# A change to a kernel

A Trainium2 kernel in raw Bass. Each change is traced through the code before it is run; then its result is given, and at the end why.

## The inputs

From the reference program:

~~~python
D_MODEL = 1024
BATCH = 1
SEQ = 256
DEPTH = 2
GRID_W = 64
CTX_LEN = 256
MLA_HEADS = 8
QK_NOPE = 64
QK_ROPE = 32
V_DIM = 64
Q_LORA = 256
KV_LORA = 128
Q_BLOCK = 128
ROPE_BASE = 10000.0
ATTN_SCALE = (QK_NOPE + QK_ROPE) ** -0.5
ATTN_W = MLA_HEADS * V_DIM
POOL_WINDOWS = (2, 4, 8, 16)
POOL_GROUPS = 4
POOL_W = D_MODEL // 2
POOL_GC = POOL_W // POOL_GROUPS
IN_W = Q_LORA + KV_LORA + QK_ROPE + POOL_W
IN_SPLITS = (Q_LORA, Q_LORA + KV_LORA, Q_LORA + KV_LORA + QK_ROPE)
MIX_W = ATTN_W + POOL_W
FNET_GROUPS = 4
FNET_GC = D_MODEL // FNET_GROUPS
D_FF_DENSE = 2816
N_EXPERTS = 8
TOP_K = 2
D_FF_EXPERT = 3584
N_EVEN = (DEPTH + 1) // 2
N_ODD = DEPTH // 2
EPS = 1e-6
kernel_name = "hybrid_mla_pool_fnet_moe_prefix_dit"
_drawn_inputs = setup_inputs
def setup_inputs(seed: int = 0) -> dict:
    key = jax.random.key(seed)
    ks = iter(jax.random.split(key, 32))
    D = D_MODEL
    HQ = MLA_HEADS * (QK_NOPE + QK_ROPE)
    HKV = MLA_HEADS * (QK_NOPE + V_DIM)
    def nrm(shape, scale):
        return jax.random.normal(next(ks), shape, jnp.float32) * scale
    return {
        "x": nrm((BATCH, SEQ, D), 1.0),
        "c": nrm((BATCH, D), 1.0),
        "ctx": nrm((BATCH, CTX_LEN, D), 1.0),
        "c_ctx": nrm((D,), 1.0),
        "ada_w": nrm((DEPTH, D, 6 * D), 0.5 * D ** -0.5),
        "ada_b": nrm((DEPTH, 6 * D), 0.02),
        "norm_mix_g": 1.0 + nrm((DEPTH, D), 0.02),
        "norm_ffn_g": 1.0 + nrm((DEPTH, D), 0.02),
        "mix_in_w": nrm((N_EVEN, D, IN_W), D ** -0.5),
        "cq_norm_g": 1.0 + nrm((N_EVEN, Q_LORA), 0.02),
        "ckv_norm_g": 1.0 + nrm((N_EVEN, KV_LORA), 0.02),
        "w_uq": nrm((N_EVEN, Q_LORA, HQ), Q_LORA ** -0.5),
        "w_ukv": nrm((N_EVEN, KV_LORA, HKV), KV_LORA ** -0.5),
        "pool_w": nrm((N_EVEN, POOL_GROUPS, POOL_GC, POOL_GC), POOL_GC ** -0.5),
        "pool_scale": 1.0 + nrm((N_EVEN, POOL_W), 0.02),
        "mix_out_w": nrm((N_EVEN, MIX_W, D), MIX_W ** -0.5),
        "ffn_w1": nrm((N_EVEN, D, D_FF_DENSE), D ** -0.5),
        "ffn_w3": nrm((N_EVEN, D, D_FF_DENSE), D ** -0.5),
        "ffn_w2": nrm((N_EVEN, D_FF_DENSE, D), D_FF_DENSE ** -0.5),
        "fnet_out_w": nrm((N_ODD, D, D), D ** -0.5),
        "router_w": nrm((N_ODD, D, N_EXPERTS), D ** -0.5),
        "moe_w1": nrm((N_ODD, N_EXPERTS, D, D_FF_EXPERT), D ** -0.5),
        "moe_w3": nrm((N_ODD, N_EXPERTS, D, D_FF_EXPERT), D ** -0.5),
        "moe_w2": nrm((N_ODD, N_EXPERTS, D_FF_EXPERT, D), D_FF_EXPERT ** -0.5),
        "final_g": 1.0 + nrm((D,), 0.02),
    }
def setup_inputs(seed=0):
    import zlib
    import numpy as np
    out = dict(_drawn_inputs(seed))
    spreads = {}
    factors = {'ctx': 4.238,
     'norm_mix_g': 6.921,
     'norm_ffn_g': 4.216,
     'cq_norm_g': 8.0,
     'ckv_norm_g': 8.0,
     'pool_scale': 6.458,
     'final_g': 2.851}
    for name, (base, spread) in spreads.items():
        noise = np.random.default_rng([zlib.crc32(name.encode()), seed]).standard_normal(out[name].shape)
        drawn = base * np.exp(spread * noise) if base else spread * noise
        out[name] = __import__('jax').numpy.asarray(drawn.astype(out[name].dtype))
    for name, factor in factors.items():
        out[name] = (out[name] * factor).astype(out[name].dtype)
    return out
~~~

## The kernel

This version passes the check below. Parts that the changes do not touch are left out, as marked.

~~~python
import math
from contextlib import ExitStack
import numpy as np
import concourse.bass as bass
from concourse import mybir
F32 = mybir.dt.float32
F32R = mybir.dt.float32r
I32 = mybir.dt.int32
ALU = mybir.AluOpType
ACT = mybir.ActivationFunctionType
AX_X = mybir.AxisListType.X
P = 128
D = 1024
KD = D // P
T = 256
TC = 256
TA = T + TC
# ... lines 18 to 23 left out
GC = D // NG
# ... lines 25 to 34 left out
UNIT = KD * 512
# ... lines 36 to 38 left out
RING = PIECE_SLOTS * PIECE
SCRATCH = UNIT_SLOTS * UNIT
ADA_UNITS = 6 * D // 512
PARTS = 3
# ... lines 43 to 46 left out
PAD = 8
# ... lines 48 to 71 left out
    return order + [("w2", BLOCKS - 1, n) for n in range(2)]
DENSE = dense_pieces()
# ... lines 74 to 80 stand in the diff
        con[:a.shape[0], CON[name][0]:CON[name][1]] = a
    put("ident", np.eye(P))
# ... lines 83 to 104 left out
    for g, w in enumerate(WINDOWS):
# ... lines 106 to 116 left out
def build(nc, vec_d, con_d, rope_d, x_d, ctx_d, ada_d, mixa_d, mixb_d, attn_d, mixout_d, ffn_d,
          dft_d, fnet_d, router_d, moe_d, out_d):
    ctx = ExitStack()
    with ctx:
        def sb(name, cols, dt=F32):
            return ctx.enter_context(nc.sbuf_tensor(name, [P, cols], dt))
        def sem(name):
            return ctx.enter_context(nc.semaphore(name))
        ring = sb("ring", RING)
# ... lines 126 to 129 left out
        ada = sb("ada", 2 * 96)
        moda = sb("moda", 5 * KD)
        rstd = sb("rstd", TA)
        small = sb("small", 240)
# ... lines 134 to 137 left out
        def view(t, at, *dims):
            n = int(np.prod(dims))
            v = t[:, at:at + n]
            if len(dims) == 2:
                return v.rearrange("p (a b) -> p a b", a=dims[0])
            if len(dims) == 3:
                return v.rearrange("p (a b c) -> p a b c", a=dims[0], b=dims[1])
            return v
# ... lines 146 to 154 left out
        h_all = view(ring, scratch + 4096, KD, TA)
        values = view(ring, scratch + 4096, 4, HEADS * VD)
        probs = view(ring, scratch + 6144, 4, TA)
        ctxT = view(ring, scratch + 8192, KD, TC)
# ... lines 159 to 167 left out
        ada_rows = view(ring, scratch + 15872, 512)
        square_l = view(ring, scratch, KD, T)
        h = view(ring, scratch + 4096, KD, T)
        gate_tmp = view(ring, scratch + 6144, 2, 2, T)
        hidden_tmp = view(ring, scratch + 7168, 2, T)
# ... lines 173 to 195 left out
        h_in = [view(split, n * 4096, KD, TA) for n in range(2)]
# ... lines 197 to 206 left out
        vec_in, con_in, x_in, ctx_in = sem("vec_in"), sem("con_in"), sem("x_in"), sem("ctx_in")
# ... lines 208 to 213 left out
        rows_ready, rows_taken, ada_ready, ada_taken = (
            sem("rows_ready"), sem("rows_taken"), sem("ada_ready"), sem("ada_taken"))
        rows_zero = sem("rows_zero")
# ... lines 217 to 222 stand in the diff
        cq_taken, kv_taken = sem("cq_taken"), sem("kv_taken")
        lora_squared, lora_mean, lora_root, lora_ready = (
# ... lines 225 to 252 left out
        ada_done = sem("ada_done")
        dve_step, pool_step = sem("dve_step"), sem("pool_step")
        out_ready, stored = sem("out_ready"), sem("stored")
        units, first_unit = [], {}
        def add(name, src, cols):
            first_unit.setdefault(name, len(units))
            units.append((src, cols))
        def add_ada(part):
            for u in range(4):
                add(f"ada{part}_{u}", ada_d[part // PARTS, 4 * (part % PARTS) + u], UNIT)
        for part in range(1):
            add_ada(part)
        add("mixa", mixa_d, KD * 512)
        add("mixb", mixb_d, KD * 416)
        for part in (1, 2, 3):
            add_ada(part)
        for n in range(2):
            add("mixout", mixout_d[n], KD * 512)
# ... lines 271 to 293 stand in the diff
        last_slots = [unit_slot(len(units) - n) for n in (3, 2, 1)]
        SLOT_ORDER = [7, 10, 11, 12, 9, 13] + [2 * u + n for u in last_slots for n in range(2)] + [6, 8]
        assert sorted(SLOT_ORDER) == list(range(PIECE_SLOTS))
        PIECES_AFTER = {first_unit[f"ffn{n}"]: (q,) for q, n in enumerate((8, 10, 12, 14))}
# ... lines 298 to 304 left out
        for name, pieces in MIXER.items():
            first_piece[name] = len(mixer_pieces)
            mixer_pieces += [(u, k, cols, MIXER_AT[name] + 2048 * (n % MIXER_BUFFERS))
                             for n, (u, k, cols) in enumerate(pieces)]
        def mixer_source(m):
            u, k, cols, _ = mixer_pieces[m]
            return view(ring, unit_slot(u) * UNIT + k * cols, 2 * cols)
        def mixer_part(m, n):
            _, _, cols, at = mixer_pieces[m]
            return view(split, at + 1024 * n, 2 * cols)
        dft_at = unit_slot(first_unit["dft"]) * UNIT
        dft_rows = view(ring, dft_at + 4 * GC, 2, 2, T)
# ... lines 317 to 323 stand in the diff
        PREP_BY = ["act" if kind in ("q", "k", "v") else "dve" for kind, _ in PREP]
        NPREP = 6
        def prep_taken(eng, n):
            s = prep_act if PREP_BY[n] == "act" else prep_dve
            eng.wait_ge(s, sum(b == PREP_BY[n] for b in PREP_BY[:n + 1]))
# ... lines 329 to 335 left out
        def _(sp):
            def unit_load(n):
                src, cols = units[n]
                s = unit_slot(n)
                if n >= UNIT_SLOTS:
                    sp.wait_ge(unit_free[s], n // UNIT_SLOTS)
                sp.dma_start(ring[:, s * UNIT:s * UNIT + cols], src).then_inc(unit_in[s], 16)
            def slot_free(q):
                slot = SLOT_ORDER[q]
                if slot in (7, 10, 11, 12):
                    sp.wait_ge(mean_ready, 2)
# ... lines 347 to 353 stand in the diff
                    sp.wait_ge(mean_ready, 4)
                else:
                    sp.wait_ge(scratch_free, 1)
            sp.dma_start(vec[:, :], vec_d).then_inc(vec_in, 16)
            sp.dma_start(xT[:, :], x_d).then_inc(x_in, 16)
            sp.dma_start(con[:, :], con_d).then_inc(con_in, 16)
            sp.dma_start(ctxT, ctx_d).then_inc(ctx_in, 16)
            for n in range(first_unit["mixb"] + 1):
                unit_load(n)
            sp.dma_start(work[:, 0:3072], attn_d).then_inc(attn_in, 16)
            sp.dma_start(work[NOPE:QK, 5248:5760], rope_d).then_inc(rope_in, 16)
            sp.dma_start(view(work, 5760, KD * EXPERTS), router_d).then_inc(router_in, 16)
            for n in range(first_unit["mixb"] + 1, len(units)):
                unit_load(n)
                for q in PIECES_AFTER.get(n, ()):
                    slot_free(q)
                    sp.dma_start(landed(q), moe_d[0, q]).then_inc(piece_in[q], 16)
            def expert_loads(e, i, start=0):
                for q in range(start, PIECES):
                    if not isinstance(i, int):
                        sp.wait_ge(e_low, PIECES * i + (q - PIECE_SLOTS + 1))
                    elif q >= PIECE_SLOTS:
                        sp.wait_ge(e_low, q - PIECE_SLOTS + 1)
                    else:
                        slot_free(q)
                    sp.dma_start(landed(q), moe_d[e, q]).then_inc(piece_in[q % PIECE_SLOTS], 16)
            expert_loads(0, 0, start=6)
            with sp.Fori(1, EXPERTS) as e:
                expert_loads(e, e)
            sp.wait_ge(loops_ready, 1)
            rounds = sp.value_load(loops[0:1, 1:2], min_val=1, max_val=MAX_ROUNDS)
            with sp.If(rounds > 1):
# ... lines 386 to 394 stand in the diff
            def link(ins):
# ... lines 396 to 398 left out
            nc.gpsimd.memset(ada_rows, 0.0).then_inc(rows_zero, 1)
# ... lines 400 to 405 stand in the diff
            pool.wait_ge(con_in, 16)
            n2, n4, n8, n16 = PADDED - 1, PADDED - 3, PADDED - 7, PADDED - 15
            link(nc.gpsimd.tensor_tensor(pool1[:, :, 0:n2], pool0[:, :, 0:n2], pool0[:, :, 1:1 + n2], ALU.add))
            link(nc.gpsimd.tensor_tensor(pool2[:, 1:, 0:n4], pool1[:, 1:, 0:n4], pool1[:, 1:, 2:2 + n4], ALU.add))
            link(nc.gpsimd.tensor_tensor(pool1[:, 2:, 0:n8], pool2[:, 2:, 0:n8], pool2[:, 2:, 4:4 + n8], ALU.add))
            link(nc.gpsimd.tensor_tensor(pool2[:, 3:, 0:n16], pool1[:, 3:, 0:n16], pool1[:, 3:, 8:8 + n16], ALU.add))
            for g, w in enumerate(WINDOWS):
                at = (pool1 if g % 2 == 0 else pool2)[:, g, PAD - w // 2:PAD - w // 2 + T]
                link(nc.gpsimd.tensor_scalar(at, at, 1.0 / w, None, ALU.mult))
                for n, ends in enumerate((at[:, 0:PAD], at[:, T - PAD:T])):
                    fix = C("edge")[:, (2 * g + n) * PAD:(2 * g + n + 1) * PAD]
                    link(nc.gpsimd.tensor_tensor(ends, ends, fix, ALU.mult))
                nc.gpsimd.tensor_tensor(at, at, pool0[:, g, PAD:PAD + T], ALU.subtract).then_inc(pooled, 1)
        @block.scalar
        def _(act):
# ... lines 421 to 425 left out
            act.wait_ge(ctx_in, 16)
            nc.scalar.activation(square[:, :, T:TA], ctxT, ACT.Square).then_inc(squared, 1)
# ... lines 428 to 434 left out
            def root(stage, source):
                act.wait_ge(mean_ready, stage + 1)
                nc.scalar.activation(rstd[:, 0:source.shape[-1]], source, ACT.Sqrt, bias=C("eps")).then_inc(root_ready, 1)
            def shifts(done, target, halves):
                for k in range(KD):
                    for n, (lo, shift) in enumerate(halves):
                        act.wait_ge(scaled, done + k * len(halves) + n + 1)
                        nc.scalar.activation(target[:, k, lo:lo + T], target[:, k, lo:lo + T], ACT.Identity,
                                             bias=shift(k)).then_inc(h_ready, 1)
            def adac(layer, part, k, who=0):
                at = 96 * layer + 2 * (KD * part + k) + who
# ... lines 446 to 452 stand in the diff
                    ins = nc.scalar.activation(h_in[0][:, k, n * T:(n + 1) * T], h_all[:, k, n * T:(n + 1) * T], ACT.Identity,
                                               bias=adac(0, 0, k, n), scale=moda[:, n * KD + k:n * KD + k + 1])
# ... lines 455 to 469 left out
            nc.scalar.activation(rstd[:, 0:T], bank[0][:, 0:T], ACT.Sqrt, bias=C("eps"),
# ... lines 471 to 473 left out
            for n, (kind, p) in enumerate(PREP):
# ... lines 475 to 498 left out
            for n in range(len(ITEMS)):
# ... lines 500 to 504 left out
                nc.scalar.activation(probs[:, n % 4, :], bank[n % 3][:, :], ACT.Exp, bias=small[:, 32 + n:33 + n],
                                     scale=SCALE, accum_out=small[:, 48 + n:49 + n]).then_inc(exp_ready, 1)
# ... lines 507 to 517 left out
                    nc.scalar.activation(square_l[:, k, :], x[:, k, :], ACT.Square).then_inc(squared, 1)
            squares(0)
# ... lines 520 to 526 stand in the diff
                    unit_wait(act, first_unit[f"ffn{q // 2}"])
                if q >= SPLITS_DENSE:
# ... lines 529 to 537 left out
                if done >= 0 and DENSE[done][0] == "w3":
                    g = DENSE[done][1]
                    act.wait_ge(hidden_ready, g + 1)
                    if g >= 2:
                        act.wait_ge(used, DENSE.index(("w2", g - 2)) + 1)
                    nc.scalar.activation(hidden_parts[g % 2][:, 0], hidden_tmp, ACT.Copy).then_inc(hidden_high, 1)
# ... lines 544 to 550 stand in the diff
                act.wait_ge(spec_ready, f + 1)
                nc.scalar.activation(spectrum[0][:, f // NG, f % NG, :], bank[2 + f % 4][:, :], ACT.Copy).then_inc(spec_high, 1)
# ... lines 553 to 558 left out
                act.wait_ge(piece_in[q % PIECE_SLOTS], 16 * (PIECES // PIECE_SLOTS) * i + 16 * (q // PIECE_SLOTS + 1))
                nc.scalar.activation(high_e[q % SPLITS], landed(q), ACT.Copy).then_inc(e_high, 1)
# ... lines 561 to 568 stand in the diff
                act.wait_ge(tok_ready, f + 1)
                nc.scalar.activation(h_tok[:, f // 2, (f % 2) * 512:(f % 2) * 512 + 512], bank[f][:, :], ACT.Copy).then_inc(tok_taken, 1)
# ... lines 571 to 573 left out
            nc.scalar.activation(small[:, 66:68], small[:, 64:66], ACT.Exp).then_inc(odds_ready, 1)
# ... lines 575 to 583 left out
            def hidden_top(i, b):
                act.wait_ge(e_turned, BLOCKS * i + (b + 1))
                if b > 0:
                    act.wait_ge(e_used, PIECES * i + (EXPERT.index(("w2", b - 1, 1)) + 1))
                nc.scalar.activation(hidden_e_parts[:, 0], bank[4][:, 0:4 * CAP].rearrange("p (a b) -> p a b", a=4),
                                     ACT.Copy).then_inc(e_hidden_high, 1)
            def expert(i):
                first = isinstance(i, int)
                for q in range(PIECES):
                    if not (first and q < SPLITS):
                        act.wait_ge(e_used, PIECES * i + (q - SPLITS + 1))
                        make_high(i, q)
                    if q == 2 and not first:
                        take_y(i)
                    done = EXPERT[q - SPLITS] if q >= SPLITS else None
                    if done and done[0] == "w1" and done[2] == 1:
                        b = done[1]
                        if not (first and b == 0):
# ... lines 602 to 622 left out
        def _(dve):
# ... lines 624 to 628 left out
            def rest(source, parts):
                return nc.vector.tensor_tensor(parts[1], source, plain(parts[0]), ALU.subtract)
# ... lines 631 to 639 left out
            def modulation(slot, name, lo, layer, part, who=0):
                at = 96 * layer + 2 * KD * part + who
                scale = ada[:, at:at + 2 * KD - who].rearrange("p (a b) -> p a b", b=2)[:, :, 0] if who == 0 else \
                    ada[:, at - 1:at - 1 + 2 * KD].rearrange("p (a b) -> p a b", b=2)[:, :, 1]
                link(nc.vector.scalar_tensor_tensor(out=moda[:, slot * KD:(slot + 1) * KD], in0=scale, scalar=1.0,
                                                    in1=V(name)[:, lo:lo + KD], op0=ALU.add, op1=ALU.mult))
            def take_rows(run):
                dve.wait_ge(rows_ready, run + 1)
                if run == 0:
                    dve.wait_ge(rows_zero, 1)
                us = RUNS[run][1]
                nc.vector.tensor_copy(rows_of(run), bank[RUNS[run][2]][:, us[0] * P:(us[-1] + 1) * P]).then_inc(rows_taken, 1)
            def take_ada(run):
                dve.wait_ge(ada_ready, run + 1)
                part, us, _, b = RUNS[run]
                at, n = 96 * (part // PARTS) + 32 * (part % PARTS) + 8 * us[0], 8 * len(us)
                turned = bank[b][:, 0:16 * n].rearrange("p (a b) -> p a b", b=32)
                for who in range(2):
                    out = ada[:, at:at + n].rearrange("p (a b) -> p a b", b=2)[:, :, who]
                    ins = nc.vector.tensor_tensor(out, turned[:, :, who], V("ada_b")[:, at // 2:(at + n) // 2], ALU.add)
                ins.then_inc(ada_taken, 1)
                dve.wait_ge(ada_taken, run + 1)
            def reciprocal(stage, n):
                dve.wait_ge(root_ready, stage + 1)
                link(nc.vector.reciprocal(rstd[:, 0:n], rstd[:, 0:n]))
            def scale(source, target, slot, lo=0):
                for k in range(KD):
                    nc.vector.scalar_tensor_tensor(out=target[:, k, lo:lo + T], in0=source[:, k, :],
                                                   scalar=moda[:, slot * KD + k:slot * KD + k + 1],
                                                   in1=rstd[:, lo:lo + T], op0=ALU.mult, op1=ALU.mult).then_inc(scaled, 1)
            def add_projected(name, banks, layer, part):
                for k in range(KD):
# ... lines 672 to 675 left out
                    at = 96 * layer + 2 * (KD * part + k)
                    nc.vector.scalar_tensor_tensor(out=x[:, k, :], in0=bank[banks[k // 2]][:, (k % 2) * T:(k % 2) * T + T],
                                                   scalar=ada[:, at:at + 1], in1=x[:, k, :],
# ... lines 679 to 694 stand in the diff
                                                 moda[:, n * KD + k:n * KD + k + 1], ada[:, 2 * k + n:2 * k + n + 1],
                                                 ALU.mult, ALU.add))
# ... lines 697 to 709 left out
            link(nc.vector.reciprocal(rstd[:, 0:T], rstd[:, 0:T]))
            for k in range(2):
                nc.vector.scalar_tensor_tensor(out=cqT[:, k, :], in0=cqT[:, k, :], scalar=V("cq_g")[:, k:k + 1],
                                               in1=rstd[:, 0:T], op0=ALU.mult, op1=ALU.mult).then_inc(lora_ready, 1)
            link(nc.vector.reciprocal(lora_sq[:, 1, :], lora_sq[:, 1, :]))
            nc.vector.scalar_tensor_tensor(out=ckvT, in0=ckvT, scalar=V("ckv_g"), in1=lora_sq[:, 1, :],
                                           op0=ALU.mult, op1=ALU.mult).then_inc(lora_ready, 1)
            dve.wait_ge(rope_in, 16)
            def roped(target, turned, tmp, cols):
                r = slice(NOPE, QK)
                cos, sin = rope[r, 0, :], rope[r, 1, :]
                for c in range(cols):
                    last = nc.vector.tensor_tensor(tmp[r, c * T:(c + 1) * T], turned[r, c * T:(c + 1) * T], sin, ALU.mult)
                for c in range(cols):
                    last = nc.vector.tensor_tensor(target(c), target(c), cos, ALU.mult)
                link(last)
                for c in range(cols):
                    last = nc.vector.tensor_tensor(target(c), target(c), tmp[r, c * T:(c + 1) * T], ALU.add)
                return last
            for n, (kind, p) in enumerate(PREP):
# ... lines 730 to 733 left out
                if kind == "kr":
# ... lines 735 to 737 left out
                    nc.vector.memset(small[:, 30:31], 0.0).then_inc(prep_dve, 1)
# ... lines 739 to 741 left out
            take_rows(1)
# ... lines 743 to 750 left out
            def normalised(n):
                dve.wait_ge(exp_ready, n + 1)
                link(nc.vector.reciprocal(small[:, 48 + n:49 + n], small[:, 48 + n:49 + n]))
                nc.vector.tensor_scalar(probs[:, n % 4, :], probs[:, n % 4, :], small[:, 48 + n:49 + n], None,
                                        ALU.mult).then_inc(probs_ready, 1)
            for n in range(len(ITEMS)):
# ... lines 757 to 759 left out
                link(nc.vector.tensor_reduce(small[:, 32 + n:33 + n], bank[n % 3][:, :], AX_X, ALU.max))
                nc.vector.tensor_scalar(small[:, 32 + n:33 + n], small[:, 32 + n:33 + n], -SCALE, None,
                                        ALU.mult).then_inc(max_ready, 1)
                if n >= 1:
                    normalised(n - 1)
                if n in ADA_TAKES:
                    (take_rows if ADA_TAKES[n] % 1 == 0 else take_ada)(int(ADA_TAKES[n]))
# ... lines 767 to 769 left out
            take_ada(3)
            modulation(2, "ffn_g", 0, 0, 4)
            modulation(3, "mix_g", KD, 1, 1)
            for g in range(NG):
                dve.wait_ge(pool_high, 2 * (g // 2) + 2)
                nc.vector.scalar_tensor_tensor(out=mixed[1][:, NG + g, :], in0=bank[3 + g // 2][:, (g % 2) * T:(g % 2) * T + T],
                                               scalar=V("pool_scale")[:, g:g + 1], in1=plain(mixed[0][:, NG + g, :]),
                                               op0=ALU.mult, op1=ALU.subtract).then_inc(pool_taken, 1)
            mixer_lows("mixout")
            add_projected("mixout", MIX_BANKS, 0, 2)
            reciprocal(1, T)
# ... lines 781 to 787 stand in the diff
                nc.vector.scalar_tensor_tensor(out=h_parts[:, 1, k, :], in0=h[:, k, :], scalar=ada[:, at:at + 1],
                                               in1=plain(h_parts[:, 0, k, :]), op0=ALU.add, op1=ALU.subtract).then_inc(h_low, 1)
            for q in range(len(DENSE)):
                coming = q - SPLITS_DENSE
                if coming >= 0 and DENSE[coming][0] == "w3":
# ... lines 793 to 798 left out
                    nc.vector.tensor_tensor(hidden_tmp, gate_tmp[:, g % 2],
                                            bank[1][:, :].rearrange("p (a b) -> p a b", a=2),
                                            ALU.mult).then_inc(hidden_ready, 1)
# ... lines 802 to 807 left out
                    dve.sem_inc(unit_free[unit_slot(u)], 1)
                if coming >= 0 and DENSE[coming][0] == "w3":
# ... lines 810 to 825 stand in the diff
            for f in range(8):
                dve.wait_ge(spec_high, f + 1)
# ... lines 828 to 836 left out
                                        ALU.subtract).then_inc(e_low, 1)
            make_low(0, 0)
# ... lines 839 to 845 stand in the diff
            def eights(at):
                return cols(at, 16).rearrange("p (a b) -> p a b", a=2)
            def one(at):
                return cols(at, 2).rearrange("p (a b) -> p a b", a=2)
# ... lines 850 to 854 left out
            for hot, top in ((hot1, top1), (hot2, top2)):
                link(nc.vector.tensor_reduce(top[:, :, 0], logit, AX_X, ALU.max))
                link(nc.vector.tensor_tensor(best, logit, top.to_broadcast(wide), ALU.is_equal))
                link(nc.vector.scalar_tensor_tensor(out=key, in0=best, scalar=-64.0,
                                                    in1=C("iota8").rearrange("p (a b) -> p a b", a=2),
                                                    op0=ALU.mult, op1=ALU.add))
                link(nc.vector.tensor_reduce(kmin[:, :, 0], key, AX_X, ALU.min))
                link(nc.vector.tensor_tensor(hot, key, kmin.to_broadcast(wide), ALU.is_equal))
                if hot is hot1:
                    link(nc.vector.scalar_tensor_tensor(out=logit, in0=hot, scalar=-3e38, in1=logit,
                                                        op0=ALU.mult, op1=ALU.add))
            link(nc.vector.tensor_tensor(mask, hot1, hot2, ALU.add))
            nc.vector.tensor_scalar(mask_all, mask, float(D), None, ALU.mult).then_inc(mask_ready, 1)
            nc.vector.tensor_tensor(cols(64, 2), top2[:, :, 0], top1[:, :, 0], ALU.subtract).then_inc(gap_ready, 1)
            def ranks(r):
                link(nc.vector.tensor_scalar(rank_at[:, :, EXPERTS * r:EXPERTS * (r + 1)], rank, -1.0 - CAP * r, None, ALU.add))
            dve.wait_ge(rank_ready, 1)
            link(nc.vector.scalar_tensor_tensor(out=rank, in0=bank[5][:, 0:16].rearrange("p (a b) -> p a b", a=2),
                                                scalar=1.0, in1=mask, op0=ALU.add, op1=ALU.mult))
            full, more = cols(200, 1), cols(201, MAX_ROUNDS - 1)
            ranks(0)
            def gates():
                dve.wait_ge(odds_ready, 1)
                odds = one(66)
                link(nc.vector.tensor_scalar(share1, odds, 1.0, None, ALU.add))
                link(nc.vector.reciprocal(share1, share1))
                link(nc.vector.tensor_tensor(share2, odds, share1, ALU.mult))
                link(nc.vector.tensor_tensor(best, hot1, share1.to_broadcast(wide), ALU.mult))
                link(nc.vector.tensor_tensor(key, hot2, share2.to_broadcast(wide), ALU.mult))
                link(nc.vector.tensor_tensor(best, best, key, ALU.add))
                for r in range(MAX_ROUNDS + 1):
                    link(nc.vector.tensor_copy(gate_at[:, :, EXPERTS * r:EXPERTS * (r + 1)], best))
                    if r:
                        ranks(r)
                dve.wait_ge(counts_ready, 1)
                link(nc.vector.tensor_reduce(full, bank[4][:, 0:8], AX_X, ALU.max))
                for r in range(1, MAX_ROUNDS):
                    link(nc.vector.tensor_scalar(cols(200 + r, 1), full, CAP * r + 0.5, None, ALU.is_gt))
                link(nc.vector.tensor_reduce(cols(210, 1), more, AX_X, ALU.add))
                link(nc.vector.tensor_scalar(cols(211, 1), cols(210, 1), float(EXPERTS), float(EXPERTS), ALU.mult, ALU.add))
                link(nc.vector.tensor_scalar(cols(212, 1), cols(210, 1), 1.0, None, ALU.add))
                link(nc.vector.tensor_copy(loops[:, :], cols(211, 2)))
                nc.vector.memset(small[:, 31:32], 0.0).then_inc(loops_ready, 1)
            def picks(i, target, sem_out, gated):
                for t in range(2):
                    if gated:
                        ins = nc.vector.tensor_scalar(target[:, t, :], C("iota"), rank_at[:, t, bass.ds(i, 1)],
                                                      gate_at[:, t, bass.ds(i, 1)], ALU.is_equal, ALU.mult)
# ... lines 903 to 916 left out
            def add_part(pair, last_turn=False):
                for k in (2 * pair, 2 * pair + 1):
                    at = 96 + 2 * (KD * 5 + k)
                    ins = nc.vector.scalar_tensor_tensor(out=x[:, k, :], in0=bank[5 + pair % 3][:, (k % 2) * T:(k % 2) * T + T],
                                                   scalar=ada[:, at:at + 1], in1=x[:, k, :],
                                                   op0=ALU.mult, op1=ALU.add)
# ... lines 923 to 930 left out
            def expert(i):
                first = isinstance(i, int)
                for q in range(PIECES):
                    done = EXPERT[q - SPLITS] if q >= SPLITS else None
                    if done and done[0] == "w3" and done[2] == 1:
# ... lines 936 to 938 left out
                        if not (first and b == 0):
                            dve.wait_ge(e_turned, BLOCKS * i + b)
                        nc.vector.tensor_tensor(hidden_e, gate_e, bank[1][0:CAP, :], ALU.mult).then_inc(e_hidden, 1)
                    if not (first and q == 0):
                        make_low(i, q)
                    if q == 2 and not first:
# ... lines 945 to 948 left out
                        hidden_rest(i, done[1] + 1)
# ... lines 950 to 955 stand in the diff
                        picks(i + 1, pick, pick_ready, False)
                hidden_rest(i, BLOCKS - 1)
# ... lines 958 to 965 stand in the diff
                expert(i)
# ... lines 967 to 971 left out
            o = view(ring, 0, KD, T)
            for k in range(KD):
                nc.vector.scalar_tensor_tensor(out=o[:, k, :], in0=x[:, k, :], scalar=V("final_g")[:, k:k + 1],
                                               in1=rstd[:, 0:T], op0=ALU.mult, op1=ALU.mult).then_inc(out_ready, 1)
        @block.tensor
        def _(pe):
            mm = nc.tensor.matmul
            def unit(n, cols):
                s = unit_slot(n)
                return view(ring, s * UNIT, KD, cols)
            def ada_unit(part, u):
                n, run = first_unit[f"ada{part}_{u}"], RUN_OF[part, u]
                unit_wait(pe, n)
                if u == RUNS[run][1][0] and run >= 1:
                    pe.wait_ge(rows_taken, run)
                w = unit(n, 512)
                for k in range(KD):
                    for j in range(4):
# ... lines 990 to 996 stand in the diff
            def ada_turn(run):
                pe.wait_ge(rows_taken, run + 1)
                if run >= 1:
                    pe.wait_ge(ada_taken, run)
                rows = rows_of(run)
                for n in range(len(RUNS[run][1])):
                    last = nc.tensor.transpose(bank[RUNS[run][3]][:, n * P:(n + 1) * P], rows[:, n * P:(n + 1) * P], C("ident"))
                last.then_inc(ada_ready, 1)
            def mean(stage, before, source, out):
                for k in range(KD):
                    if stage:
                        pe.wait_ge(squared, before + k + 1)
                    last = mm(out, C("mean"), source[:, k, :], start=(k == 0), stop=(k == KD - 1))
                last.then_inc(mean_ready, 1)
            def project(name, source, banks):
                for m in range(first_piece[name], first_piece[name] + len(MIXER[name])):
                    u, k0, cols, _ = mixer_pieces[m]
                    n = u - first_unit[name]
                    parts = [mixer_part(m, part).rearrange("p (a b) -> p a b", a=2) for part in range(2)]
                    pe.wait_ge(mixer_high, m + 1)
                    for left, right in PRODUCTS:
                        if left == 1:
                            pe.wait_ge(mixer_low, m + 1)
                        for j in range(4):
                            c = 4 * n + j
                            for k in range(2):
                                last = mm(bank[banks[c // 2]][:, (c % 2) * T:(c % 2) * T + T], parts[left][:, k, j * P:(j + 1) * P],
                                          source[right][:, k0 + k, :],
                                          start=((left, right) == PRODUCTS[0] and k0 + k == 0 and c % 2 == 0),
                                          stop=((left, right) == PRODUCTS[-1] and k0 + k == KD - 1), skip_group_check=True)
                            if (left, right) == PRODUCTS[-1] and k0 == KD - 2 and j == 1:
                                last.then_inc(proj_ready, 1)
# ... lines 1029 to 1038 stand in the diff
                u, k0, cols, _ = mixer_pieces[m]
                parts = [mixer_part(m, part).rearrange("p (a b) -> p a b", a=2) for part in range(2)]
                if m < 4:
                    outs = [(bank[1 + j // 2][:, (j % 2) * T:(j % 2) * T + T], j * P, (j + 1) * P, T, j % 2 == 0) for j in range(4)]
                else:
                    outs = [(bank[3][:, j * T:j * T + T], j * P, (j + 1) * P, T, j == 0) for j in range(2)] \
                        + [(bank[4][:, :], 256, 384, TA, True), (bank[5][0:QK, :], 320, 416, TA, True)]
                pe.wait_ge(mixer_high, m + 1)
                for left, right in PRODUCTS:
# ... lines 1048 to 1051 left out
                    for j, (out, lo, hi, n, opens) in enumerate(outs):
# ... lines 1053 to 1065 left out
            for u in range(2):
                ada_unit(1, u)
            pe.wait_ge(attn_in, 16)
            pe.wait_ge(kv_taken, 2)
            for n, (kind, p) in enumerate(PREP):
# ... lines 1071 to 1117 left out
            for n, (hd, q) in enumerate(ITEMS):
# ... lines 1119 to 1130 left out
                if n == 9:
                    ada_turn(2)
# ... lines 1133 to 1135 left out
            ada_turn(3)
# ... lines 1137 to 1139 left out
            for g, wnd in enumerate(WINDOWS):
# ... lines 1141 to 1148 left out
            for u in range(2):
                ada_unit(4, u)
            for q, (kind, g) in enumerate(DENSE):
                high, low = (view(split, n * PIECE + (q % SPLITS_DENSE) * PIECE, PIECE) for n in (0, SPLITS_DENSE))
                pe.wait_ge(high_ready, q + 1)
                if kind == "w2":
                    pe.wait_ge(hidden_low, g + 1)
                    if g == 0:
                        pe.wait_ge(ada_taken, 4)
                elif g >= 1:
                    pe.wait_ge(gate_ready if kind == "w1" else hidden_ready, g)
                for n, (w, right) in enumerate(((high, 0), (high, 1), (low, 0))):
# ... lines 1161 to 1170 left out
                    else:
                        w = w.rearrange("p (a b) -> p a b", a=KD)
                        for j in range(2):
                            for k in range(KD):
                                if q == 0 and n < 2 and j == 0:
                                    pe.wait_ge(h_low if n else h_high, k + 1)
                                last = mm(bank[kind == "w3"][:, j * T:(j + 1) * T],
                                          w[:, k, j * P:(j + 1) * P], h_parts[:, right, k, :],
# ... lines 1179 to 1193 stand in the diff
            pe.wait_ge(h_ready, KD)
            for f in range(8):
# ... lines 1196 to 1200 left out
                              start=(k == 0), stop=(k == 1))
                last.then_inc(spec_ready, 1)
# ... lines 1203 to 1209 stand in the diff
                    for t in range(2):
                        at = part * GC + (c % 2) * P
                        for left, right in PRODUCTS:
                            last = mm(bank[(6, 7, 0, 1)[c // 2]][:, (c % 2) * T:(c % 2) * T + T],
                                      spectrum[left][:, t, c // 2, at:at + P], rows_parts[right][:, part, t, :],
                                      start=(n == 0), stop=(n == 11))
                            n += 1
                if c % 2:
                    last.then_inc(four_ready, 1)
# ... lines 1219 to 1226 stand in the diff
                last = mm(bank[4][0:EXPERTS, 0:T], router[:, k, :], h[:, k, :], start=(k == 0), stop=(k == KD - 1))
            last.then_inc(logits_ready, 1)
# ... lines 1229 to 1241 left out
            mask, all0, all1 = small[:, 184:200], small[:, 224:232], small[:, 232:240]
# ... lines 1243 to 1262 left out
            def expert(i):
                first = isinstance(i, int)
                pe.wait_ge(x_high, i + 1)
                for q, (kind, b, half) in enumerate(EXPERT):
                    high, low = high_e[q % SPLITS], low_e[q % SPLITS]
                    pe.wait_ge(e_high, PIECES * i + (q + 1))
                    if kind == "w2":
                        if half == 0:
                            pe.wait_ge(e_hidden_low, BLOCKS * i + (b + 1))
                            if b == 0 and not first:
                                pe.wait_ge(y_act, i)
                                pe.wait_ge(y_dve, i)
                    elif half == 0 and not (first and b == 0):
                        pe.wait_ge(e_gate if kind == "w1" else e_hidden, BLOCKS * i + b)
                    for n, (w, right) in enumerate(((high, 0), (high, 1), (low, 0))):
# ... lines 1278 to 1301 left out
                    if not first and q in (5, 7, 9, 11):
# ... lines 1303 to 1305 left out
                    if q == 24:
                        pe.wait_ge(gated_ready, i + 1)
                        if not first:
# ... lines 1309 to 1311 left out
                        last.then_inc(spread_turned, 1)
                    if q == PIECES - 3:
# ... lines 1314 to 1320 stand in the diff
            with pe.Fori(1, turns) as i:
# ... lines 1322 to 1328 left out
def kernel(**inputs):
# ... lines 1330 to 1336 left out
    def dense(w1, w3, w2):
# ... lines 1338 to 1340 left out
        return np.stack(pieces).reshape(DENSE_UNITS, 2, P, PIECE).transpose(0, 2, 1, 3).reshape(DENSE_UNITS, P, UNIT)
# ... lines 1342 to 1358 left out
    arrays = {
# ... lines 1360 to 1362 left out
        "ada": np.stack([rows(a["ada_w"][i], 512) for i in range(2)]),
# ... lines 1364 to 1381 left out
~~~

## The check

Each version is built for the chip and then run in the instruction-level simulator with its race detector on. The run must end, and the outputs must be finite and agree with the reference within bounds. A version can fail by a data race, a semaphore race, a deadlock, NaN or inf, wrong values, a read of memory that it has not written, or a refusal by the build. The simulator fills memory that was never written with NaN and refuses most reads of bytes that still belong to an earlier tile.

## Change 1, to the kernel above

~~~diff
--- before.py
+++ after.py
@@ -74,7 +74,7 @@
 EXPERT = expert_pieces()
 PIECES = len(EXPERT)
 DENSE_UNITS = -(-len(DENSE) // 2)
-ADA_DENSE = {0: (0, 1), 2: (2,), 4: (3,)}
+ADA_DENSE = {0: ((4, 0), (4, 1)), 2: ((4, 2),), 4: ((4, 3),), 8: ((5, 2),), 10: ((5, 3),)}
 def constants():
     con = np.zeros((P, CONS), np.float32)
     def put(name, a):
@@ -217,6 +217,7 @@
         h_high, h_low = sem("h_high"), sem("h_low")
         squared, mean_ready, root_ready = sem("squared"), sem("mean_ready"), sem("root_ready")
         scaled, h_ready = sem("scaled"), sem("h_ready")
+        rooted, context_scaled = sem("rooted"), sem("context_scaled")
         gain_ready, in_high, in_low, pool_high = sem("gain_ready"), sem("in_high"), sem("in_low"), sem("pool_high")
         pads_zero = sem("pads_zero")
         mixa_ready, mixa_taken = sem("mixa_ready"), sem("mixa_taken")
@@ -271,23 +272,21 @@
         for n in range(DENSE_UNITS):
             m = min(2, len(DENSE) - 2 * n)
             if n in ADA_DENSE:
-                for u in ADA_DENSE[n]:
-                    add(f"ada4_{u}", ada_d[1, 4 + u], UNIT)
+                for part, u in ADA_DENSE[n]:
+                    add(f"ada{part}_{u}", ada_d[1, 4 * (part - PARTS) + u], UNIT)
             add(f"ffn{n}", ffn_d[n][:, 0:m * PIECE], m * PIECE)
         for u in range(2):
             add(f"ada5_{u}", ada_d[1, 8 + u], UNIT)
         add("dft", dft_d, 4 * 512)
         for n in range(2):
             add("fnet", fnet_d[n], KD * 512)
-        for u in range(2, 4):
-            add(f"ada5_{u}", ada_d[1, 8 + u], UNIT)
         unit_uses = [len(range(s, len(units), UNIT_SLOTS)) for s in range(UNIT_SLOTS)]
         def unit_slot(n):
             return n % UNIT_SLOTS
         def unit_wait(eng, n):
             eng.wait_ge(unit_in[unit_slot(n)], 16 * (n // UNIT_SLOTS + 1))
         def rows_of(run):
-            return rstd[:, T:TA] if run == 6 else ada_rows[:, 0:P * len(RUNS[run][1])]
+            return ada_rows[:, 0:P * len(RUNS[run][1])]
         def piece_view(n):
             u = first_unit[f"ffn{n // 2}"]
             return view(ring, unit_slot(u) * UNIT + (n % 2) * PIECE, PIECE)
@@ -317,7 +316,8 @@
         def landed(q):
             return view(ring, SLOT_ORDER[q % PIECE_SLOTS] * PIECE, PIECE)
         MIX_BANKS, FFN_BANKS, FNET_BANKS = (0, 1, 4, 5), (4, 5, 6, 7), (2, 3, 4, 5)
-        RUNS = [(part, (0, 1, 2, 3), 6, 7) for part in range(4)] + [(4, (0, 1, 2, 3), 2, 3), (5, (0, 1), 0, 1), (5, (2, 3), 7, 7)]
+        RUNS = [(part, (0, 1, 2, 3), 6, 7) for part in range(4)] + [(4, (0, 1, 2, 3), 2, 3), (5, (2, 3), 2, 3), (5, (0, 1), 0, 1)]
+        ADA_TURNS = {12: 4, 24: 5}
         RUN_OF = {(part, u): n for n, (part, us, _, _) in enumerate(RUNS) for u in us}
         PREP = [("kr", 0)] + [("q", p) for p in range(4)] + [(kind, p) for p in range(4) for kind in ("rot", "k")] \
             + [("v", p) for p in range(4)]
@@ -347,7 +347,7 @@
                 elif slot == 9:
                     sp.wait_ge(hidden_low, GROUPS)
                 elif slot == 13:
-                    sp.wait_ge(ada_ready, 2 * PARTS)
+                    sp.wait_ge(ada_ready, len(RUNS))
                 elif slot < 2 * UNIT_SLOTS:
                     sp.wait_ge(unit_free[slot // 2], unit_uses[slot // 2])
                 elif slot == 6:
@@ -386,9 +386,11 @@
                 with sp.Fori(1, rounds) as r:
                     with sp.Fori(0, EXPERTS) as e:
                         expert_loads(e, EXPERTS * r + e)
-            sp.wait_ge(out_ready, KD)
-            sp.dma_start(out_d, view(ring, 0, KD * T)).then_inc(stored, 16)
-            sp.wait_ge(stored, 16)
+            for c in range(4):
+                sp.wait_ge(out_ready, 2 * c + 2)
+                at = 2 * c * T
+                sp.dma_start(out_d[:, at:at + 2 * T], view(ring, at, 2 * T)).then_inc(stored, 16)
+            sp.wait_ge(stored, 4 * 16)
         @block.gpsimd
         def _(pool):
             n_step = [0]
@@ -400,6 +402,10 @@
             nc.gpsimd.memset(condp[:, :], 0.0).then_inc(rows_zero, 1)
             nc.gpsimd.memset(pool0[:, :, 0:PAD], 0.0).then_inc(pads_zero, 1)
             nc.gpsimd.memset(pool0[:, :, PAD + T:], 0.0).then_inc(pads_zero, 1)
+            pool.wait_ge(rooted, 1)
+            pool.wait_ge(ctx_in, 16)
+            for k in range(KD):
+                nc.gpsimd.tensor_tensor(h_all[:, k, T:TA], ctxT[:, k, :], rstd[:, T:TA], ALU.mult).then_inc(context_scaled, 1)
             pool.wait_ge(pads_zero, 2)
             pool.wait_ge(rows_zero, 2)
             pool.wait_ge(mixa_taken, 2)
@@ -446,7 +452,8 @@
                 return ada[:, at:at + 1]
             root(0, bank[0][:, :])
             mixer_highs("mixin", 0, MIXER_BUFFERS)
-            act.wait_ge(scaled, 2 * KD)
+            act.wait_ge(scaled, KD)
+            act.wait_ge(context_scaled, KD)
             act.wait_ge(gain_ready, 1)
             for k in range(KD):
                 for n in range(2):
@@ -520,7 +527,7 @@
             root(1, bank[6][:, 0:T])
             act.wait_ge(ada_taken, 2)
             for k in range(KD):
-                act.wait_ge(scaled, 16 + k + 1)
+                act.wait_ge(scaled, KD + k + 1)
                 nc.scalar.activation(h_parts[:, 0, k, :], h[:, k, :], ACT.Identity, bias=adac(0, 3, k)).then_inc(h_high, 1)
             for q in range(len(DENSE)):
                 if q % 2 == 0:
@@ -544,7 +551,7 @@
             squares(KD)
             root(2, bank[2][:, 0:T])
             act.wait_ge(ada_taken, 4)
-            shifts(24, h, [(0, lambda k: adac(1, 0, k))])
+            shifts(2 * KD, h, [(0, lambda k: adac(1, 0, k))])
             unit_wait(act, first_unit["dft"])
             nc.scalar.activation(rows_parts[0], dft_rows, ACT.Copy).then_inc(rows_high, 1)
             for f in range(8):
@@ -561,8 +568,8 @@
             make_high(0, 0)
             squares(2 * KD)
             root(3, bank[6][:, 0:T])
-            act.wait_ge(ada_taken, 6)
-            shifts(32, h, [(0, lambda k: adac(1, 3, k))])
+            act.wait_ge(ada_taken, 5)
+            shifts(3 * KD, h, [(0, lambda k: adac(1, 3, k))])
             act.wait_ge(logits_ready, 1)
             nc.scalar.activation(logits_e, bank[4][0:EXPERTS, 0:T], ACT.Copy).then_inc(logits_taken, 1)
             for f in range(4):
@@ -679,16 +686,16 @@
                                                    op0=ALU.mult, op1=ALU.add).then_inc(residual, 1)
             dve.wait_ge(vec_in, 16)
             reciprocal(0, TA)
+            nc.vector.memset(small[:, 28:29], 0.0).then_inc(rooted, 1)
             for k in range(KD):
-                for n, source in enumerate((x, ctxT)):
-                    nc.vector.tensor_tensor(h_all[:, k, n * T:(n + 1) * T], source[:, k, :],
-                                            rstd[:, n * T:(n + 1) * T], ALU.mult).then_inc(scaled, 1)
+                nc.vector.tensor_tensor(h_all[:, k, 0:T], x[:, k, :], rstd[:, 0:T], ALU.mult).then_inc(scaled, 1)
             take_rows(0)
             take_ada(0)
             modulation(0, "mix_g", 0, 0, 1)
             modulation(1, "mix_g", 0, 0, 1, who=1)
             nc.vector.memset(small[:, 29:30], 0.0).then_inc(gain_ready, 1)
-            dve.wait_ge(scaled, 2 * KD)
+            dve.wait_ge(scaled, KD)
+            dve.wait_ge(context_scaled, KD)
             for k in range(KD):
                 for n in range(2):
                     link(nc.vector.tensor_scalar(h_plain[:, k, n * T:(n + 1) * T], h_all[:, k, n * T:(n + 1) * T],
@@ -781,7 +788,7 @@
             for k in range(KD):
                 nc.vector.scalar_tensor_tensor(out=h[:, k, :], in0=x[:, k, :], scalar=moda[:, 2 * KD + k:2 * KD + k + 1],
                                                in1=rstd[:, 0:T], op0=ALU.mult, op1=ALU.mult).then_inc(scaled, 1)
-            dve.wait_ge(scaled, 16 + KD)
+            dve.wait_ge(scaled, 2 * KD)
             for k in range(KD):
                 dve.wait_ge(h_high, k + 1)
                 at = 2 * (KD * 3 + k)
@@ -810,16 +817,16 @@
                     dve.wait_ge(hidden_high, g + 1)
                     nc.vector.tensor_tensor(hidden_parts[g % 2][:, 1], hidden_tmp, plain(hidden_parts[g % 2][:, 0]),
                                             ALU.subtract).then_inc(hidden_low, 1)
-                if q == 11:
-                    take_rows(4)
-                if q == 15:
-                    take_ada(4)
+                if q + 1 in ADA_TURNS:
+                    take_rows(ADA_TURNS[q + 1])
+                if q - 3 in ADA_TURNS:
+                    take_ada(ADA_TURNS[q - 3])
             dve.wait_ge(used, len(DENSE))
             add_projected(None, FFN_BANKS, 0, 5)
             reciprocal(2, T)
             scale(x, h, 3)
-            take_rows(5)
-            take_ada(5)
+            take_rows(6)
+            take_ada(6)
             modulation(4, "ffn_g", KD, 1, 4)
             dve.wait_ge(rows_high, 1)
             rest(dft_rows, rows_parts).then_inc(rows_low, 1)
@@ -839,7 +846,6 @@
             add_projected("fnet", FNET_BANKS, 1, 2)
             reciprocal(3, T)
             scale(x, h, 4)
-            take_rows(6)
             dve.wait_ge(logits_turned, 1)
             def cols(at, n):
                 return small[:, at:at + n]
@@ -950,6 +956,8 @@
                     if not first and q in (9, 11, 13, 15):
                         dve.wait_ge(part_ready[(q - 9) // 2], i)
                         add_part((q - 9) // 2)
+                    if first and q == 8:
+                        gates()
                     if q == 20:
                         picks(i, pick_gated, gated_ready, True)
                     if q == 24:
@@ -958,8 +966,6 @@
                 take_gathered(i + 1)
             picks(0, pick, pick_ready, False)
             take_gathered(0)
-            gates()
-            take_ada(6)
             expert(0)
             turns = dve.value_load(loops[0:1, 0:1], min_val=EXPERTS, max_val=EXPERTS * MAX_ROUNDS)
             with dve.Fori(1, turns) as i:
@@ -990,7 +996,7 @@
                         last = mm(bank[RUNS[run][2]][32 * j:32 * j + 32, u * P:(u + 1) * P], cond[:, k, :],
                                   w[:, k, j * P:(j + 1) * P], start=(k == 0), stop=(k == KD - 1))
                 last.then_inc(ada_done, 1)
-                pe.wait_ge(ada_done, 4 * part + u + 1)
+                pe.wait_ge(ada_done, sum(len(RUNS[r][1]) for r in range(run)) + RUNS[run][1].index(u) + 1)
                 pe.sem_inc(unit_free[unit_slot(n)], 1)
                 if u == RUNS[run][1][-1]:
                     pe.sem_inc(rows_ready, 1)
@@ -1029,10 +1035,9 @@
                     last.then_inc(mixer_used, 1)
             pe.wait_ge(con_in, 16)
             pe.wait_ge(cond_ready, 1)
-            ada_unit(0, 0)
             pe.wait_ge(squared, 2)
             mean(0, 0, square, bank[0][:, :])
-            for u in range(1, 4):
+            for u in range(4):
                 ada_unit(0, u)
             ada_turn(0)
             for m in range(len(MIXER["mixin"])):
@@ -1179,15 +1184,15 @@
                                           start=(n == 0 and j == 0 and k == 0), stop=(n == 2 and k == KD - 1),
                                           skip_group_check=True)
                 last.then_inc(used, 1)
-                for u in ADA_DENSE.get((q + 1) // 2, ()) if q % 2 and q > 1 else ():
-                    ada_unit(4, u)
-                if q == 12:
-                    ada_turn(4)
+                for part, u in ADA_DENSE.get((q + 1) // 2, ()) if q % 2 else ():
+                    ada_unit(part, u)
+                if q in ADA_TURNS:
+                    ada_turn(ADA_TURNS[q])
             pe.wait_ge(hidden_ready, GROUPS)
             mean(2, 2 + KD, square_l, bank[2][:, 0:T])
             for u in range(2):
                 ada_unit(5, u)
-            ada_turn(5)
+            ada_turn(6)
             u = first_unit["dft"]
             unit_wait(pe, u)
             chan = view(ring, unit_slot(u) * UNIT, 2, 2 * GC)
@@ -1203,7 +1208,7 @@
             pe.wait_ge(spec_low, 8)
             pe.wait_ge(rows_low, 1)
             pe.sem_inc(unit_free[unit_slot(u)], 1)
-            pe.wait_ge(ada_taken, 6)
+            pe.wait_ge(ada_taken, 7)
             for c in range(KD):
                 n = 0
                 for part in range(2):
@@ -1219,8 +1224,6 @@
             pe.wait_ge(four_low, 4)
             project("fnet", fourier, FNET_BANKS)
             mean(3, 2 + 2 * KD, square_l, bank[6][:, 0:T])
-            for u in range(2, 4):
-                ada_unit(5, u)
             pe.wait_ge(router_in, 16)
             for k in range(KD):
                 pe.wait_ge(h_ready, KD + k + 1)
@@ -1314,7 +1317,6 @@
                         gather(i + 1)
             pe.wait_ge(tok_taken, 4)
             gather(0)
-            ada_turn(6)
             expert(0)
             pe.wait_ge(loops_ready, 1)
             turns = pe.value_load(loops[0:1, 0:1], min_val=EXPERTS, max_val=EXPERTS * MAX_ROUNDS)
~~~

### Trace

1. Hunks in order.
 - `ADA_DENSE` now holds (part, u) pairs and adds (5,2) before ffn8 and (5,3) before ffn10; these units no longer come after fnet.
 - New semaphores `rooted`, `context_scaled`.
 - `rows_of` always returns `ada_rows`.
 - `RUNS`: run 5 = part 5 units (2,3), banks 2/3; run 6 = part 5 units (0,1), banks 0/1. `ADA_TURNS = {12: 4, 24: 5}`.
 - Slot 13 waits `ada_ready` for 7 instead of 6.
 - The output goes out in four DMAs.
 - Pool scales the context half of `h_all`; ACT and DVE wait counts on `scaled` shrink by 8.
 - `ada_taken` waits renumbered; `gates()` moves into `expert(0)` at q == 8; PE `ada_done` count rewritten; `ada_unit(0, 0)` moves after `mean(0)`.

2. `scaled` counts. Before, stage 0 gave 16 increments and later stages began at 16, 24, 32. Now DVE gives 8, then ffn 8..16, then `scale(x, h, 3)` 16..24, then `scale(x, h, 4)` 24..32. The waits read `KD`, `KD + k + 1`, `2 * KD` on DVE, `shifts(2 * KD, ...)`, `shifts(3 * KD, ...)`. First shift waits 17, last 24; then 25 to 32. All agree.

3. Pool's context scaling reads `rstd[:, T:TA]` after `rooted`. The reciprocal is `link(...)`; its body is left out, but in `normalised` the same helper stands before a dependent read, so it waits for completion. The memset with `rooted` follows on DVE. `small[:, 28:29]` is a fresh column beside 29, 30 and 31; exponents use 32 up. Pool writes `h_all[:, k, T:TA]`, DVE writes `[0:T]`: disjoint. Operands are SBUF, legal for GpSimd. ACT waits both counts at 8 before reading, as does DVE.

4. Could `h_all` overwrite something Pool is using? `h_all` covers scratch 4096 to 8192, `ctxT` 8192 to 10240. The former DVE writer had the same address after `reciprocal(0)`, and Pool's write is ordered behind that through `rooted`. Later overwriters of this scratch follow ACT's and DVE's waits on `context_scaled`. `ctxT` is next overwritten by later scratch users, all downstream of h_in, hence of that count. Pool's later `mixa_taken` wait is delayed by `rooted`, which depends on `mean(0)`.

5. Does the early wait make a cycle? Pool needs `rooted` ← DVE `root_ready` ← ACT root(0) ← PE `mean(0)`. PE before that waits `con_in`, `cond_ready`, `squared`. Pool's memsets precede its wait. `rows_zero` is raised on Pool before it; `take_rows(0)` needs just 1. If Pool contributes to `cond_ready`, the printed memsets come earlier. No cycle is visible. In lines 386-405 of the kernel, `condp` is zeroed on Pool before the wait, as needed.

6. PE `ada_unit` order. Part 0 now all after the mean; `last` uses bank 6, mean uses bank 0. `ada_done`: run 0 gives 1..4, run 3 gives 13..16, run 4 gives 17..20, run 5 (2,3) gives 21, 22, run 6 (0,1) gives 23, 24. Execution order: (4,0),(4,1) before DENSE; then the loop. Same values as issue order.

7. Loop trips. Condition `q % 2`, key `(q + 1) // 2`. q=3 gives key 2: (4,2). q=7 gives key 4: (4,3). q=12 turns run 4. q=15 gives key 8: (5,2); q=19 gives key 10: (5,3). q=24 turns run 5. The dropped `q > 1` matters at q=1: key 1, absent; key 0 never arises. D_FF 2816 over 256 per w1/w3 piece gives 11 groups; the order ends with two w2 per block. DENSE length: 11 w1, 11 w3, 11 w2 = 33 if w2 is one piece per group (`("w2", g - 2)`), so q=24 and 27 exist and `DENSE_UNITS` = 17; keys 8 and 10 exist.

8. Unit order versus consumption: ffn8 holds pieces 16,17; its ada unit sits just before, consumed by PE after q=15. Loading is sequential through the ring. Does a unit wait on something PE reaches only later? (5,2) is freed at q=15, before PE needs pieces 16 on. The slot then goes to a unit UNIT_SLOTS later. ACT's conversion runs ahead of PE by SPLITS_DENSE pieces, as with keys 2 and 4. PE at q=15 waits `rows_taken` ≥ 5 for run 5's first unit: DVE's `take_rows(4)` happens at q + 1 = 12, q = 11.

9. Does `take_rows(4)` at DVE q=11 block something? It needs `rows_ready` 5, from PE after q=7. DVE at q=11 has made lows for pieces up to 11; PE at q=7 needs pieces ≤ 7 and `hidden_ready` for groups produced by DVE at coming = q − SPLITS_DENSE. This position is the old `q == 11`. For run 5, `take_rows(5)` at q=23 needs `rows_ready` 6 from PE after q=19: the same distance of four pieces. PE at q=24 `ada_turn(5)` waits `rows_taken` 6 and `ada_taken` 5; `take_ada(4)` sits at DVE q=15 (15−3=12). Run 5's `take_ada` at q=27 needs PE past q=24, distance three, as 15 is to 12. Piece kinds by alternation w1, w3, w2 have period 3 and 12 shifts by a whole period: same phase, so same dependence.

10. Banks 2 and 3 during dense: FFN uses 0, 1 and 4 to 7. Run 5 matmuls write bank 2 columns 256 to 511 from q=15 after `rows_taken` 5, so DVE's copy is over. Run 5 transposes go to bank 3 at q=24 after `ada_taken` 5, so run 4's read is done. `mean(2)` then writes bank 2 `[0:T]`; it opens with start in the same bank where DVE's `take_rows(5)` read, but that is awaited through `ada_turn(5)`. Closed.

11. `rows_of` for run 5 uses `ada_rows[0:256]`. For `us = (2, 3)`, source columns 256:512 match. `take_rows(5)` overwrites `ada_rows` read by `ada_turn(4)` transposes: `take_ada(4)` on DVE waited `ada_ready` 5 first. `take_rows(6)` follows `take_ada(5)` likewise. `take_ada(5)` writes `ada` at 96+64+16=176, n=16; run 6 at 160. Disjoint, correct.

12. `ada_taken` waits: ACT's `act.wait_ge(ada_taken, 5)` for part 3 of layer 1, `adac(1, 3)`: at = 96+48+2k... part index 3 within layer 1. Global parts 3, 4, 5 are 32 wide, so offset 48 to 63 lies in global part 4, runs 4. Count 5 means runs 0 to 4. Modulation 4 at part 4 covers offsets 64 to 79, global part 5 units 0,1: run 6, taken just before. Gate part 5 offsets 80 to 95: run 5. `add_part` follows the DVE `ada_taken` wait in `take_ada`. Gate part 2 covers 32 to 47, run 4.

13. PE bank 0/1 for run 6 after dense: `rows_taken` ≥ 6 precedes, and `hidden_ready` GROUPS precedes. Later `pe.wait_ge(ada_taken, 7)` guards Fourier's banks 0 and 1. Slot 13 waits `ada_ready` 7, the last transpose of `ada_rows` at scratch 15872, which lies in slot 13 if scratch starts at slot 6: 15872/2048 = 7.75, giving 13. That signal now comes before fnet; anything else in slot 13 after it? Before, 6 meant run 5, part 5 (0,1), at the same program point. Unchanged.

14. SP in `PIECES_AFTER`: pieces 0 to 3 use slots 7, 10, 11, 12 after ffn8..14; `slot_free` there waits `mean_ready` 2. Pieces 4 and 5 use 9, 13 — q=5 perhaps elsewhere in left-out lines. SP holding at `ada_ready` 7 needs units up to ada5_1, already issued if q=5 sits in a later entry; the former 6 needed the same unit. `last_slots` and `unit_uses` are derived from `len(units)`, which is unchanged in total, with the last three units now dft, fnet, fnet rather than fnet, ada5_2, ada5_3. All are freed: dft by PE, visibly; fnet's by DVE, before experts.

15. Freed late? Expert pieces 6 on need slots of dft first, freed after `spec_low` and `rows_low`. But do DVE's or ACT's reads of the dft slot all finish by then? `rest(dft_rows, ...)` raised `rows_low`, after `rows_high`. PE `chan` reads precede. Closed.

16. `gates()` moves to DVE q == 8 of `expert(0)`, after `make_low`. It reads `bank[4][:, 0:8]` under `counts_ready`. Question: does `expert(0)` on PE write bank 4 before that? `hidden_top` on ACT reads `bank[4][:, 0:4 * CAP]`, the transposed hidden, written by PE in `e_turned`. With `EXPERT` beginning w1, w1, w3, w3, b=0's turn comes after the w3 half 1 and DVE's `hidden_e`, handled at DVE q = SPLITS + 3. If SPLITS is 4, that is q=7, before `gates()` at q=8. PE's turn can then write bank 4 while the counts are still unread. Unless PE waits `loops_ready`, which stands only after `expert(0)`: `expert(0)` then `pe.wait_ge(loops_ready, 1)`.

17. Test the order. Formerly `gates()` preceded `expert(0)` on DVE, so every `hidden_e`, hence every turn, came after the counts read. The value SPLITS is in left-out lines, as is where PE's turn lies. DVE at q − SPLITS handles `done`; with `if q == 24`/PE pieces printed the turn of block 0 follows `e_hidden` 1. If SPLITS ≥ 6, `hidden_e` for b=0 comes at DVE q = 9 or later, after the gates. `e_low` and `e_high` slots: SPLITS buffers of 2048 fp32 high and low must fit in `split`; `h_in` shows `split` holds 8192 columns at least, which gives two buffers of high plus low. `SPLITS_DENSE` is separate.

18. `split` also holds the mixer parts. The expert prologue `if not (first and q < SPLITS): act.wait_ge(e_used, ...)` with `make_high(0, 0)` printed earlier alone for ACT and `make_low(0, 0)` for DVE; `if not (first and q == 0): make_low`. The w3 case with SPLITS ≤ 4 puts `hidden_e` before q=8, so PE's transpose into bank 4 columns 0:4*CAP, awaiting only `e_hidden`, is not behind the counts read. A wrong or racing count would follow. A `hidden_rest` reading bank 4 also occurs around q=8.

19. Weighing. Counts, banks 2/3, `ada_rows` and units hold. Bank 4 is the open place: its DVE count read moved behind the earliest `e_hidden`, which previously ordered it. A small SPLITS, plausible from the 8192 columns of `split`, puts the PE write ahead of that read; a larger one, or counts awaited on unseen PE lines, closes it. The output split closes: chunk c waits 2c+2 in-order DVE increments. The forecast leans to a data race on bank 4, with real chance of a pass.

Verdict before the run: it fails with a data race (chance of passing: 50 in 100).

### Result

The version passed the check.

## Why change 1 passed

A near version deadlocked:

~~~text
DeadlockException: Deadlock detected!
simulate(): machine quiescent with 10 timeline(s) still parked — deadlock:
  Core 0: PE waits for an instruction of its own.
  The program has branches, so an instruction said to be still to come may never run.
  Core 0: PE is stuck at I-5538 (EventSemaphore, just before kernel.py:1172): ada_done (Sem228) is 21 and must be >= 23. PE I-5775 (Matmult, kernel.py:996) would add 1, but comes 228 instructions after this wait, on the same engine; 2 more instructions would add to it.
[cut]
~~~

From that version to this one:

~~~diff
--- before.py
+++ after.py
@@ -997,5 +997,5 @@
                                   w[:, k, j * P:(j + 1) * P], start=(k == 0), stop=(k == KD - 1))
                 last.then_inc(ada_done, 1)
-                pe.wait_ge(ada_done, 4 * part + u + 1)
+                pe.wait_ge(ada_done, sum(len(RUNS[r][1]) for r in range(run)) + RUNS[run][1].index(u) + 1)
                 pe.sem_inc(unit_free[unit_slot(n)], 1)
                 if u == RUNS[run][1][-1]:
~~~

The riskiest place is the self-wait after each adaLN unit. The change runs part 5 units 2 and 3 inside the dense loop, before units 0 and 1, and `RUNS` now lists `(5, (2, 3), 2, 3)` ahead of `(5, (0, 1), 0, 1)`. `ada_done` counts finished units in execution order.

Parts 0 to 4 give 20, so unit (5,2) raises it to 21. The near version kept `pe.wait_ge(ada_done, 4 * part + u + 1)`, which asks 4·5+2+1 = 23. PE parks there: the message reads 21, must be >= 23. Two increments are missing, and the three still to come, I-5775 and two more, stand after the wait on the same engine, so no schedule can meet it.

The passing line sums run lengths before the run and adds the index within it: 20+0+1 = 21, then 22, 23 and 24 for (5,3), (5,0) and (5,1), each equal to the count the unit has just produced. The deciding rule comes from the code and the message: an engine must not wait on increments that it issues only later. That the chip would hang likewise follows from the wait itself, but was not run.

The bank 4 order around the moved `gates()` is not settled by printed lines; the simulator's pass reports no race there.

The trace in hindsight. Step 19 went wrong; steps 16 and 17 only put the question, under conditions on `SPLITS`. Step 18 says PE's transpose into bank 4 is "awaiting only `e_hidden`", yet no printed line shows where that transpose stands or what it awaits. Step 19 then leans to a race by calling a small `SPLITS` plausible from the 8192 columns that `h_in` needs, but that is only a lower bound on `split`, and step 17 itself allowed a larger value.

The printed code puts `gates()` after `make_low` at q == 8 and before `picks(i, pick_gated, gated_ready, True)` at q == 20, so the gate values are ready for their printed use. It shows no conflicting PE write to bank 4. On printed lines this was an open question, not a finding, and the run found no such fault in the passing version.

Step 6 computed 21, 22, 23 and 24 correctly, which closes the real risk, but did not evaluate the replaced `4 * part + u + 1`, whose 23 at (5,2) shows why the line had to change. Step 7's clause "the order ends with two w2 per block" fits the expert order, whose entries have three parts such as `("w2", b - 1, 1)`, not the dense order with its `("w2", g - 2)`; its count of 33 does not rest on that clause.

To carry over. When units are reordered under one counting semaphore, recompute every wait from execution order and compare it with the count reached by that point on the same engine. A conflict that needs an unprinted write or constant remains a question.
